# A change to a kernel

A Trainium2 kernel in Tile. Each change is traced through the code before it is run; then its result is given, and at the end why.

## The inputs

From the reference program:

~~~python
D_MODEL = 1024
BATCH = 1
SEQ = 2048
DEPTH = 1
D_PLE = 256
GRID_W = 64
D_SSM = 512
SSM_GROUP = 16
N_SSM_GROUPS = D_SSM // SSM_GROUP
SSM_STATE = 64
DT_MIN = 1e-3
DT_MAX = 1e-1
D_NA = 512
NA_HEADS = 8
NA_HEAD_DIM = D_NA // NA_HEADS
NA_ROWS_MAX = 8
NA_COLS = 16
D_MIX = D_SSM + D_NA
D_IN_PROJ = 2 * D_SSM + 4 * D_NA
EPS = 1e-6
kernel_name = "hybrid_s5_natten_sandwich_ple_encoder"
_drawn_inputs = setup_inputs
def setup_inputs(seed: int = 0) -> dict:
    key = jax.random.key(seed)
    ks = jax.random.split(key, 24)
    f32 = jnp.float32
    G, P, H = N_SSM_GROUPS, SSM_STATE, SSM_GROUP
    nrm = lambda kk, shape, s: jax.random.normal(kk, shape, f32) * s
    n_idx = jnp.arange(P, dtype=f32)
    return {
        "x": nrm(ks[0], (BATCH, SEQ, D_MODEL), 1.0),
        "p": nrm(ks[1], (DEPTH, BATCH, SEQ, D_PLE), 1.0),
        "norm_pre": 1.0 + nrm(ks[2], (DEPTH, D_MODEL), 0.02),
        "norm_post": 1.0 + nrm(ks[3], (DEPTH, D_MODEL), 0.02),
        "w_in": nrm(ks[4], (DEPTH, D_MODEL, D_IN_PROJ), D_MODEL ** -0.5),
        "ssm_a_re": -0.5 + nrm(ks[5], (DEPTH, 2, G, P), 0.01),
        "ssm_a_im": math.pi * n_idx + nrm(ks[6], (DEPTH, 2, G, P), 0.01),
        "ssm_log_dt": jax.random.uniform(ks[7], (DEPTH, 2, G), f32,
                                         minval=math.log(DT_MIN), maxval=math.log(DT_MAX)),
        "ssm_b_re": nrm(ks[8], (DEPTH, 2, G, P, H), H ** -0.5),
        "ssm_b_im": nrm(ks[9], (DEPTH, 2, G, P, H), H ** -0.5),
        "ssm_c_re": nrm(ks[10], (DEPTH, 2, G, H, P), P ** -0.5),
        "ssm_c_im": nrm(ks[11], (DEPTH, 2, G, H, P), P ** -0.5),
        "ssm_d": nrm(ks[12], (DEPTH, G, H), 1.0),
        "w_glu": nrm(ks[13], (DEPTH, D_SSM, D_SSM), D_SSM ** -0.5),
        "b_glu": nrm(ks[14], (DEPTH, D_SSM), 0.01),
        "na_rpb": nrm(ks[15], (DEPTH, NA_HEADS, 2 * NA_ROWS_MAX - 1, 2 * NA_COLS - 1), 0.02),
        "w_out": nrm(ks[16], (DEPTH, D_MIX, D_MODEL), D_MIX ** -0.5),
        "w_ple": nrm(ks[17], (DEPTH, D_PLE, D_MODEL), D_PLE ** -0.5),
        "ple_norm": 1.0 + nrm(ks[18], (DEPTH, D_MODEL), 0.02),
        "w_ple_gate": nrm(ks[19], (DEPTH, D_MODEL, D_MODEL), D_MODEL ** -0.5),
    }
def setup_inputs(seed=0):
    import zlib
    import numpy as np
    out = dict(_drawn_inputs(seed))
    spreads = {}
    factors = {'norm_post': 15.007,
     'ssm_a_re': 200.0,
     'b_glu': 8.0,
     'na_rpb': 8.0,
     'ple_norm': 110.069,
     'ssm_b_re': 2.847,
     'ssm_b_im': 2.842,
     'ssm_c_re': 2.823,
     'ssm_c_im': 2.821}
    for name, (base, spread) in spreads.items():
        noise = np.random.default_rng([zlib.crc32(name.encode()), seed]).standard_normal(out[name].shape)
        drawn = base * np.exp(spread * noise) if base else spread * noise
        out[name] = __import__('jax').numpy.asarray(drawn.astype(out[name].dtype))
    for name, factor in factors.items():
        out[name] = (out[name] * factor).astype(out[name].dtype)
    return out
~~~

## The kernel

This version passes the check below. Parts that the changes do not touch are left out, as marked.

~~~python
import itertools
import math
from contextlib import ExitStack
import numpy as np
import concourse.bass as bass
import concourse.tile as tile
from concourse import mybir
F32 = mybir.dt.float32
F32R = mybir.dt.float32r
I32 = mybir.dt.int32
AF = mybir.ActivationFunctionType
ALU = mybir.AluOpType
PSUM = bass.MemoryType.PSUM
DRAM = bass.MemoryType.DRAM
S = 2048
DM = 1024
KT = DM // 128
G = 32
H = 16
T = 8
FAC = T + 1
NTAB = T + 2
NCH = S // T
NPR = NCH // 2
FINE, COARSE = 16, NPR // 16
NROT = FINE + COARSE + 1
GB = 2
NB = G // GB
GD = 2 * GB
EPS = 1e-6
RATE = (8.9, 12.1)
STEPS = 64
# ... lines 33 to 37 left out
def ap_of(t, offset, dims):
    return bass.AP(t.tensor, t.offset + offset, dims)
class Layer:
    def __init__(self, ctx, tc, a):
        self.ctx, self.tc, self.nc, self.a = ctx, tc, tc.nc, a
    def rsqrt_small(self, pool, v, shape, tag):
# ... lines 44 to 48 left out
        nc.vector.tensor_scalar(r.bitcast(I32), i, -1, 0x5F3759DF, ALU.mult, ALU.add)
        for _ in range(3):
            nc.vector.tensor_mul(t, r, r)
            nc.vector.scalar_tensor_tensor(t, t, -0.5, v, ALU.mult, ALU.mult)
            nc.vector.scalar_tensor_tensor(r, t, 1.5, r, ALU.add, ALU.mult)
        return r
    def slot(self, tag, n, shape=(128, 4096), dt=F32):
        return self.xp.tile(list(shape), dt, tag=tag, name=n, bufs={"A": 5, "B": 2, "C": 1}[tag])
    class Ring:
        def __init__(self, slot, off, shape, n):
            self.size = math.prod(shape)
            self.views = [self.shaped(slot[:, off + i * self.size : off + (i + 1) * self.size], shape) for i in range(n)]
# ... lines 61 to 69 left out
            self.at = (self.at + 1) % len(self.views)
            return self.views[self.at]
    def setup(self):
        nc, tc, a, ctx = self.nc, self.tc, self.a, self.ctx
        self.const = ctx.enter_context(tc.tile_pool(name="const", bufs=1))
        self.dram = ctx.enter_context(tc.tile_pool(name="dram", bufs=1, space=DRAM))
        c = self.const
        self.ps = ctx.enter_context(tc.tile_pool(name="ps", bufs=1, space=PSUM))
# ... lines 78 to 83 stand in the diff
        self.u_scr = [d.tile([128, T, NCH], F32, name=f"u_scr{m}") for m in range(4)]
        self.y_scr = [d.tile([4, 128, T, 64], F32, name=f"y_scr{b}") for b in range(4)]
        self.q_scr = [d.tile([128, S], F32, name=f"q_scr{m}") for m in range(4)]
        self.kk_scr = [d.tile([128, S], F32, name=f"kk_scr{m}") for m in range(4)]
        self.v_scr = [d.tile([4, 4, 128, 128], F32, name=f"v_scr{m}") for m in range(4)]
        self.zn_scr = [d.tile([128, 4, 512], F32, name=f"zn_scr{b}") for b in range(4)]
        self.zs_scr = [d.tile([128, 4, 512], F32, name=f"zs_scr{b}") for b in range(4)]
        self.k_scr = [d.tile([H, GB, 240], F32, name=f"k_scr{n}") for n in range(NB)]
        self.tab_scr = d.tile([128, NB, NTAB, 2, GD], F32, name="tab_scr")
        self.rot_scr = d.tile([128, NB, 2, GD, NROT], F32, name="rot_scr")
        self.ys_scr = [d.tile([128, 4, 512], F32, name=f"ys_scr{b}") for b in range(4)]
        self.yn_scr = [d.tile([128, 4, 512], F32, name=f"yn_scr{b}") for b in range(4)]
# ... lines 96 to 101 stand in the diff
        self.xh.append(self.slot(th, f"xh{b}", (128, KT, 512), F32R))
        self.xl.append(self.slot(tl, f"xl{b}", (128, KT, 512), F32R))
        xl, xh = self.xl[b], self.xh[b]
        xt = a["xT"].rearrange("(k p) t -> p k t", p=128)
        for k in range(KT):
            xr = self.xs.tile([128, 512], F32, tag="xr", name="xr", bufs=4)
            nc.sync.dma_start(xr, xt[:, k, 512 * b : 512 * b + 512])
            g = self.gpre[:, k : k + 1]
            nc.scalar.activation(xh[:, k, :], xr, AF.Copy, scale=g)
            nc.vector.scalar_tensor_tensor(xl[:, k, :], xr, g, xh.bitcast(F32)[:, k, :], ALU.mult, ALU.subtract)
            if k % 2:
                yield
    def row_sums(self, b):
        nc = self.nc
        ss = self.xs.tile([128, 4, 2], F32, tag="ss", name="ss", bufs=2)
        for i, e in itertools.product(range(4), range(2)):
# ... lines 118 to 123 left out
        nc.vector.tensor_scalar(var, var, 1.0 / DM, EPS, ALU.mult, ALU.add)
        return self.rsqrt_small(self.xs, var, [128, 4], "rx")
    def row_scale(self, b, r):
# ... lines 127 to 132 left out
        nc.scalar.copy(self.rbc[:, 512 * b : 512 * b + 512], pb)
    def w_tiles(self, pool):
        return [pool.tile([128, KT, 128], F32R, tag=t, name=t) for t in ("wh", "wl")]
    def load_half(self, w, col, half, mul=1.0):
        nc = self.nc
        wh, wl = w
        sl = slice(4 * half, 4 * half + 4)
        wr = self.rp.tile([128, 4, 128], F32, tag="raw", name="wr", bufs=2)
        nc.sync.dma_start(wr, self.a["w_in"].rearrange("(k p) c -> p k c", p=128)[:, sl, col : col + 128])
        nc.scalar.mul(wh[:, sl], wr, mul)
        nc.vector.scalar_tensor_tensor(wl[:, sl], wr, mul, wh.bitcast(F32)[:, sl], ALU.mult, ALU.subtract)
    def load_w(self, col, pool=None, mul=1.0):
        w = self.w_tiles(pool or self.wp)
# ... lines 146 to 148 left out
    def dense(self, *args, **kw):
        return self.run_steps(self.dense_steps(*args, **kw))
    @staticmethod
    def run_steps(steps):
        while True:
            try:
                next(steps)
            except StopIteration as e:
                return e.value
    def dense_steps(self, w, b, banks=4, tag=None):
        nc = self.nc
        wh, wl = w
        ps = self.bank(banks) if tag is None else self.tagged(tag)
        n = 0
        for k in range(KT):
            for st, mv in ((wh, self.xh[b]), (wh, self.xl[b]), (wl, self.xh[b])):
                nc.tensor.matmul(ps, st[:, k, :], mv[:, k, :], start=n == 0, stop=n == 3 * KT - 1)
                n += 1
                yield
        return ps
    def bank(self, n=3):
        self.nbank = (self.nbank + 1) % n
        return self.tagged(("pm", "pm", "pm", "pv")[self.nbank])
    def tagged(self, t):
        return self.ps.tile([128, 512], F32, tag=t, name="pd", bufs={"pm": 3, "pv": 1}.get(t, 2))
    def ps2(self, tag):
        return self.ps.tile([128, 512], F32, tag=tag, name="p_" + tag, bufs=2)
    def project(self, col, evac, out=None):
        w = self.load_w(col, mul=0.125 if 1024 <= col < 1536 else 1.0)
        for b in range(4):
            ps = self.dense(w, b)
            if b == 0 and out is not None:
                with self.tc.issue_after(self.last_pe()):
                    self.ssm_out(*out)
            evac(b, ps, self.rbc[:, 512 * b : 512 * b + 512])
    def start(self):
        nc, a = self.nc, self.a
        w = [self.w_tiles(self.xs if m == 2 else self.wp) for m in range(3)]
        x = self.load_x(0)
        for half in range(2):
            for m in range(3):
# ... lines 190 to 192 left out
                if m != 1:
                    next(x, None)
# ... lines 195 to 201 left out
        for b in range(4):
            if b < 3:
                self.run_steps(self.load_x(b + 1))
            r = self.row_sums(b)
            ps = []
            for m in range(3):
                ps.append(self.dense(w[m], b, tag=("pv", "qk", "qk")[m] if b % 2 else "pm"))
# ... lines 209 to 212 left out
    def ev_u(self, m):
        def f(b, ps, rb):
            nc = self.nc
            t = self.ev.tile([128, T, 64], F32, tag="ev", name="ev_u")
            nc.vector.tensor_mul(
                t[:, ::-1, :], ps.rearrange("p (c t) -> p t c", t=T), rb.rearrange("p (c t) -> p t c", t=T)
            )
            nc.sync.dma_start(self.u_scr[m][:, :, 64 * b : 64 * b + 64], t)
        return f
    def ev_z(self, scr, m, mul):
        def f(b, ps, rb):
            nc = self.nc
            t = self.ev.tile([128, 512], F32, tag="ev", name="ev_z")
            nc.vector.scalar_tensor_tensor(t, ps, mul, rb, ALU.mult, ALU.mult)
# ... lines 227 to 233 stand in the diff
            nc = self.nc
            t = self.ev.tile([128, 512], F32, tag="ev", name="ev_q")
            v = lambda z: z.rearrange("p (r j c) -> p j r c", j=4, c=16)
            nc.vector.tensor_mul(t.rearrange("p (j r c) -> p j r c", j=4, c=16), v(ps), v(rb))
            nc.sync.dma_start(self.q_scr[m][:, 512 * b : 512 * b + 512], t)
        return f
    def rotated(self, t, ps, rb):
# ... lines 241 to 244 left out
    def rot_rows(self, b):
        for lo in (0, 4):
            row = (8 * b + lo - 4) % 32
            yield slice(64 * lo, 64 * lo + 256), slice(64 * row, 64 * row + 256)
    def ev_k(self, m):
        def f(b, ps, rb):
# ... lines 251 to 253 left out
            for s, d in self.rot_rows(b):
                nc.sync.dma_start(self.kk_scr[m][:, d], t[:, s])
        return f
    def ev_v(self, m):
        def f(b, ps, rb):
# ... lines 259 to 261 left out
            w3 = lambda x: ap_of(x, 56, [list(x.ap[0]), [64, 8], [-56, 2], [1, 8]])
# ... lines 263 to 268 left out
            nc.scalar.copy(vt, pt.rearrange("p (i c) -> p i c", i=4))
            v = self.v_scr[m].rearrange("i j p d -> i p j d")
# ... lines 271 to 273 left out
    def ssm_tables(self):
# ... lines 275 to 277 left out
        p, c = self.gt, self.st
# ... lines 279 to 283 left out
        nc.sync.dma_start(ld, ap_of(a["log_dt"], 0, [[0, 128], [1, N]]))
# ... lines 285 to 287 left out
        E.tensor_scalar(nsgn, sgn, -1.0, 1.0, ALU.mult, ALU.mult)
# ... lines 289 to 296 left out
        nc.scalar.activation(rot[:, :, 0, :, NROT - 1], w(t1), AF.Exp, scale=2.0 * T)
        E.tensor_mul(phi, dt, ai)
        E.tensor_scalar(k, phi, 1.0 / TWO_PI, MAGIC, ALU.mult, ALU.add)
        E.tensor_scalar(k, k, MAGIC, 1.0, ALU.subtract, ALU.mult)
# ... lines 301 to 303 left out
        for cc in (c1, c2, c3):
            E.tensor_scalar(t1, k, -cc, 1.0, ALU.mult, ALU.mult)
# ... lines 306 to 310 left out
        V.tensor_scalar(ab, phi, -1.0, None, ALU.mult)
        V.tensor_max(ab, ab, phi)
        nc.scalar.activation(cos, ab, AF.Sin, scale=-1.0, bias=hpi)
# ... lines 314 to 316 left out
        rpt = lambda k0, n, ri: ap_of(tab, (k0 * 2 + ri) * GD, [list(tab.ap[0]), [NTAB * 2 * GD, NB], [0, n], [1, GD]])
# ... lines 318 to 323 left out
        E.tensor_scalar(w(nre), one(1, 0), -1.0, 1.0, ALU.add, ALU.mult)
# ... lines 325 to 336 left out
        E.tensor_scalar(one(FAC, 1), w(t1), sgn, 1.0, ALU.mult, ALU.mult)
        def cmul(src, by, dst, n, ent, rpt):
            if n > 2:
                cmul(src, by, dst, 2, ent, rpt)
                return cmul(src + 2, by, dst + 2, n - 2, ent, rpt)
            t = [p.tile([128, NB, 2, GD], F32, tag=f"cm{i}", name=f"cm{i}")[:, :, 0:n, :] for i in range(4)]
            for o, x, y in zip(t, (0, 1, 0, 1), (0, 1, 1, 0)):
                E.tensor_mul(o, ent(src, n, x), rpt(by, n, y))
# ... lines 345 to 348 left out
        E.tensor_scalar(ent(0, T + 1, 1), ent(0, T + 1, 1), sgn, 1.0, ALU.mult, ALU.mult)
        nc.sync.dma_start(self.tab_scr, tab)
        rent = lambda k0, n, ri: rot[:, :, ri, :, k0 : k0 + n].rearrange("p n g k -> p n k g")
        rrpt = lambda k0, n, ri: ap_of(rot, ri * GD * NROT + k0,
# ... lines 353 to 357 left out
        for ri, x in enumerate((cos, sin)):
            E.tensor_scalar(rot[:, :, ri, :, 1], w(x), 1.0, 1.0, ALU.mult, ALU.mult)
# ... lines 360 to 363 left out
        cmul(1, 8, 9, 4, rent, rrpt)
        cmul(5, 8, 13, 3, rent, rrpt)
        cmul(8, 8, FINE + 1, 1, rent, rrpt)
        for n in (1, 2, 4):
            cmul(FINE + 1, FINE + n, FINE + n + 1, min(n, COARSE - 1 - n), rent, rrpt)
        E.tensor_scalar(rot[:, :, 1, :, :], rot[:, :, 1, :, :], sgn, 1.0, ALU.mult, ALU.mult)
        nc.sync.dma_start(self.rot_scr, rot)
# ... lines 371 to 376 stand in the diff
        tab = w.tile([128, NTAB, 2, GD], F32, tag="tab", name="tab", bufs=2)
        nc.sync.dma_start(tab, self.tab_scr[:, n])
        rt = w.tile([128, 2, GD, NROT], F32, tag="rt", name="rt", bufs=2)
        nc.sync.dma_start(rt, self.rot_scr[:, n])
        raw = w.tile([128, 4, GD, H], F32, tag="raw", name="raw", bufs=1)
        nc.sync.dma_start(raw, a["bc"][:, n])
        sh = [128, GD, H]
# ... lines 384 to 386 left out
        E.tensor_mul(y1, raw[:, 0], bc(0))
        E.tensor_mul(y2, raw[:, 1], bc(1))
        E.tensor_add(y1, y1, y2)
        nc.vector.stream_shuffle(y2, y1, SWAP)
        E.tensor_scalar(raw[:, 2:4], raw[:, 2:4], self.nsgn, 1.0, ALU.mult, ALU.mult)
        et = w.tile([128, GD, T, H], F32, tag="et", name="et", bufs=1)
        gt = w.tile([128, GD, T + 1, H], F32, tag="gt", name="gt", bufs=2)
        tmp = w.tile([128, GB, T + 1, H], F32, tag="gtmp", name="gtmp", bufs=1)
        def gen(out, x1, x2, d, k0, step, cnt):
            sel = slice(GB * d, GB * d + GB)
            sh4 = [128, GB, cnt, H]
            co = lambda ri: ap_of(tab, k0 * 2 * GD + ri * GD + GB * d,
                                  [list(tab.ap[0]), [1, GB], [step * 2 * GD, cnt], [0, H]])
# ... lines 400 to 405 left out
        gen(et, y1, y2, 0, 0, 1, T)
        gen(et, y1, y2, 1, T - 1, -1, T)
        gen(gt, raw[:, 2], raw[:, 3], 0, 0, 1, T + 1)
        gen(gt, raw[:, 2], raw[:, 3], 1, T, -1, T + 1)
        ru = w.tile([128, 2, GD, COARSE, FINE], F32, tag="ru", name="ru", bufs=2)
        rt2 = w.tile([128, GD, COARSE, FINE], F32, tag="gtmp", name="rt2", bufs=1)
        fine = lambda ri: rt[:, ri, :, 0:FINE].unsqueeze(2).to_broadcast([128, GD, COARSE, FINE])
        coarse = lambda ri: rt[:, ri, :, FINE : FINE + COARSE].unsqueeze(3).to_broadcast([128, GD, COARSE, FINE])
# ... lines 414 to 419 left out
        pw = self.ps2("qk")
        for i in range(GD):
            nc.tensor.transpose(pw[:, 128 * i : 128 * i + 128], et[:, i].rearrange("p t h -> p (t h)"), self.ident)
        win = w.tile([128, GD, 128], F32, tag="win", name="win", bufs=2)
        nc.scalar.copy(win, pw.rearrange("p (g s) -> p g s", g=GD))
        pk = self.ps2("qk")
        kal = self.ev.tile([H, GB, 240], F32, tag="ev", name="kal")
        for g in range(GB):
# ... lines 428 to 430 left out
            nc.tensor.matmul(pg[:, 112:240], y1[:, g, :], gt[:, g, :T, :].rearrange("p t h -> p (t h)"),
                             start=False, stop=g == GB - 1, skip_group_check=True)
        nc.scalar.copy(kal, pk[0:H, 0 : 240 * GB].rearrange("p (g x) -> p g x", g=GB))
        for g in range(GB):
            col = GB * n + g
            nc.vector.scalar_tensor_tensor(kal[:, g, 112:128], self.ident[0:H, 0:H], self.dcol[:, col : col + 1],
                                           kal[:, g, 112:128], ALU.mult, ALU.add)
        m = w.tile([128, GB, 128], F32, tag="m", name="m", bufs=2)
        nc.sync.dma_start(self.k_scr[n], kal)
        nc.sync.dma_start(m, ap_of(self.k_scr[n], 0, [[16, T], [GB * 240, H], [240, GB], [1, 128]]))
        return tab, rt, ru, win, gt, m
    def ssm_scan(self, n, tab, rt, ru, win, gt, m):
# ... lines 443 to 450 left out
        rev = lambda t, base: ap_of(t, base + NCH - 1, [list(t.ap[0]), [-1, NCH]])
        for d in range(2):
# ... lines 453 to 456 left out
            nc.scalar.copy(x[:, GB * d : GB * d + GB, 1:], pv.rearrange("p (g c) -> p g c", g=GB))
# ... lines 458 to 461 left out
        def times(src, re, im, op, n=NPR, out=None):
            sw, t = new("sw")[:, :, 0:n], new("t")[:, :, 0:n] if out is None else out
            V.stream_shuffle(sw, src, SWAP)
            V.tensor_mul(t, src, re)
# ... lines 466 to 468 left out
        step = lambda ri, n: tab[:, T, ri, :].unsqueeze(2).to_broadcast([128, GD, n])
        V.tensor_add(two, two, times(one, step(0, NPR), step(1, NPR), ALU.add))
        v = times(two, f3(ru[:, 0]), f3(ru[:, 1]), ALU.subtract)
        for i in range(GD):
            V.tensor_tensor_scan(v[:, i], rt[:, 0, i, NROT - 1 : NROT].to_broadcast([128, NPR]), v[:, i], 0.0, ALU.mult, ALU.add)
        times(v, f3(ru[:, 0]), f3(ru[:, 1]), ALU.add, out=two)
        nx = NPR - 1
        V.tensor_add(one[:, :, 1:], one[:, :, 1:], times(two[:, :, 0:nx], step(0, nx), step(1, nx), ALU.add, nx))
        return n, m, u, gt, x, rev
    def ssm_out(self, n, m, u, gt, x, rev):
        nc, w = self.nc, self.sw
        py = self.ps2("qk")
        for g in range(GB):
# ... lines 482 to 484 left out
            nc.tensor.matmul(o, gt[:, GB + g, :T, :].rearrange("p t h -> p (t h)"), rev(x, (GB + g) * (NCH + 1)),
# ... lines 486 to 488 left out
        for g in range(GB):
            gg = GB * n + g
            for b in range(4):
                nc.sync.dma_start(
                    self.y_scr[b][gg // 8, 16 * (gg % 8) : 16 * (gg % 8) + 16].rearrange("h t c -> t h c"),
                    y[:, g, 64 * b : 64 * b + 64],
                )
    def phase1(self):
        tc, nc = self.tc, self.nc
        self.es1 = es = ExitStack()
        P = lambda name, bufs, **kw: es.enter_context(tc.tile_pool(name=name, bufs=bufs, **kw))
        self.st = P("st", 1)
        self.rbc = self.st.tile([128, S], F32, name="rbc")
        self.wp = P("wp", 2)
        self.ev = P("ev", 3)
        with tc.tile_pool(name="xs", bufs=1) as self.xs, tc.tile_pool(name="gt", bufs=1) as self.gt:
# ... lines 505 to 509 left out
        jobs += [(2560 + 128 * m, self.ev_z(self.zn_scr, m, 0.5)) for m in range(4)]
        jobs.append((512, self.ev_z(self.zs_scr, 0, 0.25)))
        with tc.tile_pool(name="sw", bufs=1) as self.sw:
# ... lines 513 to 517 left out
        self.rt = self.ctx.enter_context(tc.tile_pool(name="rt", bufs=1, side="right"))
        tail = P("tail", 1)
        ws = [self.load_w(512 + 128 * m, tail if m == 3 else None) for m in range(1, 4)]
        self.tail = [(w, self.ev_z(self.zs_scr, m + 1, 0.25)) for m, w in enumerate(ws)]
        for b in range(2):
            for _ in self.zs(b):
                pass
    def zs(self, b):
        for w, ev in self.tail:
            ps = yield from self.dense_steps(w, b, 3)
            ev(b, ps, self.rbc[:, 512 * b : 512 * b + 512])
    def glu_weights(self):
# ... lines 530 to 566 stand in the diff
                for k in range(4):
                    for st, mv in ((self.wgh, gh), (self.wgh, gl), (self.wgl, gh)):
                        nc.tensor.matmul(ps, st[:, k, 128 * m : 128 * m + 128], mv[:, k, :], start=n == 0, stop=n == 11)
# ... lines 570 to 581 stand in the diff
        s5 = self.rt.tile([128, 4096], F32, tag="P", name="na4", bufs=1)
        s6 = self.rt.tile([128, 4096], F32, tag="D", name="na5", bufs=1)
        self.b_bm = R(s1, 0, (2, 3, 512), 1) + R(s2, 0, (2, 3, 512), 1)
        self.b_q, self.b_y = R(s1, 3072, (512,), 2), R(s2, 3072, (512,), 2)
        self.b_k, self.b_v = R(s3, 0, (1024,), 2), R(s3, 2048, (8, 128), 2)
        self.b_s, self.b_zn = R(s4, 0, (512,), 6), R(s4, 3072, (512,), 2)
        self.b_pt = R(s5, 0, (2048,), 2) + R(s6, 0, (2048,), 2)
    def na_units(self):
        nc, a = self.nc, self.a
        unit = 0
        for blocks in ((1, 2), (3, 0)):
            for hp in range(4):
                kind = None
                for n, i in enumerate(blocks):
                    it = (0, 1, 1, 2)[i]
                    kt = (1, None, None, 0)[i]
# ... lines 598 to 629 stand in the diff
        n, rows = (512, ((0, 16),)) if kt is None else (384, ((8 * kt, 8), (8 - 4 * kt, 4)))
        at = 0
        for r0, nr in rows:
            for par in range(2):
                own = slice(64 * par, 64 * par + 64)
                kk = k[own]
                mv = ap_of(kk, max(16 * (j - 1), 0) + 64 * r0,
# ... lines 637 to 639 left out
        for par in range(2):
            s = self.b_s()[:, 0:n]
            mn, sm, rs = (c.tile([128, 1], F32, tag=t, name=t, bufs=8) for t in ("mn", "sm", "rs"))
            nc.vector.tensor_tensor_reduce(out=s, in0=ps[par][:, 0:n], in1=bm[:, par, (0, 1, 1, 2)[j], 0:n], scale=-1.0,
                                           scalar=3e38, op0=ALU.add, op1=ALU.min, accum_out=mn)
            nc.scalar.activation(s, s, AF.Exp, bias=mn, scale=-1.0, accum_out=sm)
            nc.vector.reciprocal(rs, sm)
            nc.gpsimd.tensor_scalar(s, s, rs, 1.0, ALU.mult, ALU.mult)
            out.append(s)
        return out
    def turn(self, j, ss, pts, kt):
        nc = self.nc
        for s, pT in zip(ss, pts):
            pt = self.ps2("pt")
            n = 512 if kt is None else 384
            for x in range(0, n, 128):
                nc.tensor.transpose(pt[:, x : x + 128], s[:, x : x + 128], self.ident)
            nc.scalar.copy(pT[:, n * j : n * j + n], pt[:, 0:n])
    def weigh(self, po, jk, v, pts, kt, first, last):
        (qa, ha), (qb, hb) = ((0, 1), (3, 1)) if jk == 3 else ((jk, int(jk > 0)), (jk + 1, 0))
        n, wide = (512, 2) if kt is None else (384, 1)
        at = lambda q, h: n * q + 128 * wide * h
        for rb in range(wide):
            for par in range(2):
                own = slice(64 * par, 64 * par + 64)
                pw = po[own]
                o = ap_of(pw, 128 * qa, [list(pw.ap[0]), [128 * (qb - qa), 2], [1, 128]])
                pT = pts[par]
                mv = ap_of(pT, at(qa, ha) + 128 * rb, [list(pT.ap[0]), [at(qb, hb) - at(qa, ha), 2], [1, 128]])
                self.nc.tensor.matmul(o, v[:, 4 * (rb if kt is None else kt) + jk, own], mv,
                                      start=first and rb == 0, stop=last and rb == wide - 1, skip_group_check=True)
    def weigh_rest(self, po, j, v, pts, kt):
        for par in range(2):
            own = slice(64 * par, 64 * par + 64)
            self.nc.tensor.matmul(po[own, 128 * j : 128 * j + 128], v[:, 4 - 4 * kt + j, own],
# ... lines 675 to 681 stand in the diff
        def turn(t):
            if 0 <= t < STEPS:
                u, j, ss, pp = st[t]
                run(self.turn, j, ss, pp, u[6])
# ... lines 686 to 692 stand in the diff
                    st[t] = (u, j, self.scores(j, u[1], u[2], u[4], u[6]), pts)
# ... lines 694 to 700 stand in the diff
                    run(self.weigh, self.po, (j - 1) % 4, v, pp, kt, n == 1, False)
                    if kt is not None:
                        for jj in js[0 if n == 1 else n : n + 1]:
                            run(self.weigh_rest, self.po, jj, v, pp, kt)
                if n == 3:
# ... lines 706 to 736 stand in the diff
        for es, k in itertools.product(halves, range(nk)):
            for n, (st, mv) in enumerate(((xh, wh), (xh, wl), (xl, wh))):
                for e in es:
                    nc.tensor.matmul(ps[e], st[:, k, :], mv[k][:, 512 * e : 512 * e + 512],
                                     start=k == 0 and n == 0, stop=k == nk - 1 and n == 2)
                    yield
    def rstd_rows(self, srcs, junk, tag, mul=None):
        nc, p = self.nc, self.mp
        n = len(srcs)
        w = DM // n
        ss = p.tile([128, n], F32, tag=tag + "ss", name=tag + "ss", bufs=2)
        for e, src in enumerate(srcs):
            nc.scalar.activation(junk[:, w * e : w * e + w], src, AF.Square, accum_out=ss[:, e : e + 1])
        var = p.tile([128, 1], F32, tag=tag + "var", name=tag + "var", bufs=2)
        if n == 2:
            nc.vector.tensor_add(var, ss[:, 0:1], ss[:, 1:2])
        nc.vector.tensor_scalar(var, var if n == 2 else ss, 1.0 / DM, EPS, ALU.mult, ALU.add)
        r = self.rsqrt_small(p, var, [128, 1], tag)
# ... lines 755 to 794 stand in the diff
        order = [4 * i + t for i in (1, 2, 3, 0) for t in range(4)]
        beside = self.beside(order)
        self.attended = 0
        due = [0.0]
        def fill(t):
            due[0] += 2 * RATE[0 if t < STEPS // 2 + 4 else 1]
            while due[0] >= 1:
                due[0] -= 1
                with tc.issue_after(self.last_pe()):
                    next(beside, None)
        self.na_buffers()
        for _ in range(AHEAD):
# ... lines 807 to 816 stand in the diff
        self.e_t, self.e_th = R(s1, 0, (DM,), 2), R(s1, 2048, (DM,), 2)
        self.plen = self.slot("C", "plen")[:, 0:DM]
        nc.sync.dma_start(self.plen, ap_of(a["plen"], 0, [[0, 128], [1, DM]]))
        nxt = self.ple_in(order[0])
        for n, t in enumerate(order):
            cur = nxt
            if n < 15:
                nxt = self.ple_in(order[n + 1])
            self.ple_out(t, *cur, gw, pw, n == 15)
    def ple_in(self, t):
        nc, a = self.nc, self.a
        p = self.mp
        h1 = self.e_h1()
        xt = p.tile([128, DM], F32, tag="y", name="xt", bufs=2)
        nc.sync.dma_start(h1, self.o_scr[t])
        pr = self.e_pr()
        ph, pl = (p.tile([128, 2, 128], F32R, tag="th", name=n, bufs=4) for n in ("ph", "pl"))
        nc.sync.dma_start(pr, a["pT"].rearrange("(k p) t -> p k t", p=128)[:, :, 128 * t : 128 * t + 128])
        nc.scalar.copy(ph, pr)
        nc.vector.tensor_sub(pl, pr, ph.bitcast(F32))
        hh, hl = (p.tile([128, KT, 128], F32R, tag=n, name=n, bufs=2) for n in ("yh", "yl"))
        r = self.rstd_rows([h1], xt, "rm")
        nc.sync.dma_start(xt, a["x"][128 * t : 128 * t + 128, :])
        nc.vector.scalar_tensor_tensor(h1, h1, r, self.npost, ALU.mult, ALU.mult)
        nc.vector.tensor_add(h1, h1, xt)
        for q in range(2):
# ... lines 843 to 847 left out
            nc.scalar.copy(hh[:, 4 * q : 4 * q + 4], p4)
            nc.vector.tensor_sub(hl[:, 4 * q : 4 * q + 4], p4, hh.bitcast(F32)[:, 4 * q : 4 * q + 4])
        return h1, ph, pl, hh, hl
    def ple_out(self, t, h1, ph, pl, hh, hl, gw, pw, last):
        nc, a, p = self.nc, self.a, self.mp
        pe = [self.ps2("qk") for e in range(2)]
        self.run_steps(self.mm_tok(pe, ph, pl, *pw))
        e_ = self.e_t()
        r = self.rstd_rows(pe, e_, "re", mul=0.5)
        for e in range(2):
            sl = slice(512 * e, 512 * e + 512)
            nc.vector.scalar_tensor_tensor(e_[:, sl], pe[e], r, self.plen[:, sl], ALU.mult, ALU.mult)
        pg = [self.bank(4) for e in range(2)]
        self.run_steps(self.mm_tok(pg, hh, hl, *gw, halves=((0,), (1,)) if last else ((0, 1),)))
        th = self.e_th()
        for e in range(2):
            sl = slice(512 * e, 512 * e + 512)
            nc.scalar.activation(th[:, sl], pg[e], AF.Tanh, scale=0.5)
            nc.vector.scalar_tensor_tensor(th[:, sl], th[:, sl], 1.0, e_[:, sl], ALU.add, ALU.mult)
            if last:
                nc.vector.tensor_add(th[:, sl], th[:, sl], h1[:, sl])
                nc.sync.dma_start(a["out"][128 * t : 128 * t + 128, sl], th[:, sl])
        if not last:
            nc.gpsimd.tensor_add(th, th, h1)
            nc.sync.dma_start(a["out"][128 * t : 128 * t + 128, :], th)
# ... lines 873 to 876 left out
IN_ORDER = ["x", "xT", "pT", "gpre", "npost", "plen", "w_in", "w_glu", "b_glu", "w_out", "w_ple", "w_gate",
            "a_re", "a_im", "log_dt", "bc", "ssm_d", "bias", "ident", "sgn"]
def biases(rpb):
    out = np.full((4, 2, 3, 3, 128, 512), -BIG, np.float32)
    for it, i in enumerate((0, 1, 3)):
        for jt, j in enumerate((0, 1, 3)):
            qr, qc = (8 * i + np.arange(128) // 16)[:, None], (16 * j + np.arange(128) % 16)[:, None]
            r0, c0 = np.clip(qr - 4, 0, 24), np.clip(qc - 8, 0, 48)
            r = np.concatenate([np.stack(np.meshgrid(np.arange(2), x, np.arange(16), indexing="ij"), -1).reshape(-1, 3)
                                for x in ((np.arange(8, 16), np.arange(4, 8)), (np.arange(16),),
                                          (np.arange(8), np.arange(8, 12)))[it]])
            half, rr, cc = r.T
# ... lines 889 to 891 left out
            out[:, :, it, jt][:, :, at[0], at[1]] = rpb[:, (kr - qr + 7)[at], (kc - qc + 15)[at]].reshape(4, 2, -1)
    return np.ascontiguousarray(out.transpose(0, 2, 4, 1, 3, 5))
def lay_out(inp):
    f = lambda v: np.ascontiguousarray(v)
    z = {k: np.asarray(v) for k, v in inp.items()}
    st = lambda re, im: np.stack([re.reshape(4, 16, *re.shape[1:]), im.reshape(4, 16, *im.shape[1:])], 1).reshape(
# ... lines 898 to 901 left out
    a_re, a_im = (gdo(z[k][0]).T for k in ("ssm_a_re", "ssm_a_im"))
# ... lines 903 to 906 left out
    return {
        "x": f(z["x"][0]), "xT": f(z["x"][0].T), "pT": f(z["p"][0, 0].T),
        "gpre": f(z["norm_pre"][0].reshape(8, 128).T), "npost": f(z["norm_post"][0]), "plen": f(z["ple_norm"][0]),
        "w_in": f(z["w_in"][0]), "w_glu": f(z["w_glu"][0]), "b_glu": f(z["b_glu"][0].reshape(4, 128).T),
        "w_out": f(z["w_out"][0]), "w_ple": f(z["w_ple"][0]), "w_gate": f(z["w_ple_gate"][0]),
# ... lines 912 to 930 left out
~~~

## The check

Each version is built for the chip and then run in the instruction-level simulator with its race detector on. The run must end, and the outputs must be finite and agree with the reference within bounds. A version can fail by a data race, a semaphore race, a deadlock, NaN or inf, wrong values, a read of memory that it has not written, or a refusal by the build. The simulator fills memory that was never written with NaN and refuses most reads of bytes that still belong to an earlier tile. Tile gives a tile its slot at its first write; tiles of one tag take their slots in the order in which the code first writes them, while other ready work may be reordered; a deadlock over slots is found when the kernel is built.

## Change 1, to the kernel above

~~~diff
--- before.py
+++ after.py
@@ -78,6 +78,7 @@
         self.xp = ctx.enter_context(tc.tile_pool(name="xp", bufs=1))
         self.rp = ctx.enter_context(tc.tile_pool(name="rp", bufs=1))
         self.nbank = -1
+        self.step, self.stores = None, []
         self.ident = c.tile([128, 128], F32, name="ident")
         self.gpre = c.tile([128, KT], F32, name="gpre")
         d = self.dram
@@ -96,6 +97,25 @@
         self.o_scr = [d.tile([128, DM], F32, name=f"o_scr{t}") for t in range(16)]
     def last_pe(self):
         return next(i for i in reversed(self.nc.cur_bb.bb.instructions) if i.engine == mybir.EngineType.PE)
+    def load(self, out, in_):
+        if self.step is None:
+            self.nc.sync.dma_start(out, in_)
+        else:
+            with self.tc.issue_after(self.last_of(mybir.EngineType.SP)):
+                self.nc.sync.dma_start(out, in_)
+    def store(self, out, in_, then=lambda: None):
+        if self.step is None:
+            self.nc.sync.dma_start(out, in_)
+            then()
+        else:
+            self.stores.append((self.step, out, in_, then))
+    def flush(self, step):
+        while self.stores and self.stores[0][0] < step:
+            _, out, in_, then = self.stores.pop(0)
+            self.load(out, in_)
+            then()
+    def last_of(self, engine):
+        return next(i for i in reversed(self.nc.cur_bb.bb.instructions) if i.engine == engine)
     def load_x(self, b):
         nc, a = self.nc, self.a
         th, tl = ("AA", "AA", "AB", "BC")[b]
@@ -227,7 +247,7 @@
             th = self.ev.tile([128, 512], F32, tag="ev", name="ev_th")
             nc.scalar.activation(th, t, AF.Tanh, scale=0.5 / mul)
             nc.vector.scalar_tensor_tensor(t, th, 1.0, t, ALU.add, ALU.mult)
-            nc.sync.dma_start(scr[b][:, m], t)
+            self.store(scr[b][:, m], t)
         return f
     def ev_q(self, m):
         def f(b, ps, rb):
@@ -371,6 +391,8 @@
         self.nsgn = nsgn
         self.dcol = c.tile([H, G], F32, name="dcol")
         nc.sync.dma_start(self.dcol, a["ssm_d"])
+        self.bg = c.tile([128, 4], F32, name="bg")
+        nc.sync.dma_start(self.bg, a["b_glu"])
     def ssm_gen(self, n):
         nc, a, w = self.nc, self.a, self.sw
         E = nc.gpsimd
@@ -530,37 +552,62 @@
         nc, a = self.nc, self.a
         w = self.slot("B", "glu_w").bitcast(F32R)
         self.wgh, self.wgl = (w[:, o : o + 2048].rearrange("p (k c) -> p k c", k=4) for o in (0, 2048))
-        for k in range(4):
-            wr = self.rp.tile([128, 512], F32, tag="raw", name="raw", bufs=2)
-            nc.sync.dma_start(wr, a["w_glu"][128 * k : 128 * k + 128, :])
-            nc.scalar.copy(self.wgh[:, k], wr)
-            nc.vector.tensor_sub(self.wgl[:, k], wr, self.wgh.bitcast(F32)[:, k])
-        bg = self.const.tile([128, 4], F32, name="bg")
-        nc.sync.dma_start(bg, a["b_glu"])
         self.bgh = self.const.tile([128, 4], F32, name="bgh")
-        nc.vector.tensor_scalar(self.bgh, bg, 0.5, None, ALU.mult)
+        nc.vector.tensor_scalar(self.bgh, self.bg, 0.5, None, ALU.mult)
+        rows = [(a["w_glu"][128 * k : 128 * k + 128, :], self.wgh[:, k], self.wgl[:, k]) for k in range(4)]
+        yield from self.pieces(rows)
+    def pieces(self, rows):
+        nc = self.nc
+        raws = []
+        for n, (src, h, l) in enumerate(itertools.chain(rows, [(None,) * 3] * 2)):
+            if src is not None:
+                r = self.rp.tile([128, 512], F32, tag="raw", name="raw", bufs=2)
+                self.load(r, src)
+                raws.append((r, h, l))
+            if n >= 1:
+                if n > 1 or src is None:
+                    yield
+            if len(raws) == 2 or (src is None and raws):
+                r, h, l = raws.pop(0)
+                nc.scalar.copy(h, r)
+                nc.vector.tensor_sub(l, r, h.bitcast(F32))
+    def beside_of(self, steps, pieces, every):
+        for n, _ in enumerate(steps):
+            if n % every == every - 1:
+                next(pieces, None)
+            yield
+        for _ in pieces:
+            pass
     def glu_buffers(self):
         x = self.slot("A", "glu_x")
-        self.g_set = [x[:, o : o + 1024].rearrange("p (k c) -> p k c", k=4) for o in (0, 1024, 2048)]
-    def glu(self, b):
+        g, gh, gl = (x[:, o : o + 1024].rearrange("p (k c) -> p k c", k=4) for o in (0, 1024, 2048))
+        self.g_sets = [(g, gh.bitcast(F32R), gl.bitcast(F32R))]
+    def glu_more_buffers(self):
+        p = self.mp
+        g = p.tile([128, 4, 256], F32, tag="y", name="g", bufs=2)
+        self.g_sets.append((g, *(p.tile([128, 4, 256], F32R, tag=n, name="g" + n, bufs=2) for n in ("yh", "yl"))))
+        zs = [p.tile([128, 2, 512], F32, tag=n, name="zs", bufs=2) for n in ("o", "o", "y", "yh")]
+        self.zs_ring = itertools.cycle([z[:, e] for z in zs for e in range(2)])
+    def glu_in(self, b, t):
+        nc = self.nc
+        g, gh, gl = self.g_sets[t // 4]
+        self.load(g.rearrange("p k (t c) -> p k t c", t=4), self.y_scr[b][:, :, t : t + 4].rearrange("k p t c -> p k t c"))
+        nc.scalar.copy(gh, g)
+        nc.vector.tensor_sub(gl, g, gh.bitcast(F32))
+        return g, gh, gl
+    def zs_in(self, b):
+        zs = [next(self.zs_ring) for m in range(4)]
+        for m in range(4):
+            self.load(zs[m], self.zs_scr[b][:, m])
+        return zs
+    def glu(self, blocks, first, pieces):
         nc, p = self.nc, self.mp
-        zs = [p.tile([128, 2, 512], F32, tag="o", name="zs", bufs=2) for _ in range(2)]
-        for e in range(2):
-            nc.sync.dma_start(zs[e], self.zs_scr[b][:, 2 * e : 2 * e + 2])
-        for t in (0, 4):
-            if t:
-                g = p.tile([128, 4, 256], F32, tag="y", name="g", bufs=2)
-                gh, gl = (p.tile([128, 4, 256], F32R, tag=n, name="g" + n, bufs=2) for n in ("yh", "yl"))
-            else:
-                g, gh, gl = self.g_set
-                gh, gl = gh.bitcast(F32R), gl.bitcast(F32R)
-            nc.sync.dma_start(g.rearrange("p k (t c) -> p k t c", t=4), self.y_scr[b][:, :, t : t + 4].rearrange("k p t c -> p k t c"))
-            nc.scalar.copy(gh, g)
-            nc.vector.tensor_sub(gl, g, gh.bitcast(F32))
-            v = [z.rearrange("p m (c t) -> p m t c", t=T)[:, :, t : t + 4] for z in zs]
-            for e in range(2):
-                ge = g[:, 2 * e : 2 * e + 2].rearrange("p m (t c) -> p m t c", t=4)
-                nc.gpsimd.tensor_mul(v[e], v[e], ge)
+        parts = [(b, t) for b in blocks for t in (0, 4)]
+        nxt, zn = first, self.zs_in(blocks[0])
+        for i, (b, t) in enumerate(parts):
+            g, gh, gl = nxt
+            if t == 0:
+                zs = zn
             for m in range(4):
                 ps = self.bank()[:, 0:256]
                 n = 0
@@ -570,12 +617,18 @@
                         n += 1
                         if n % 2:
                             yield
+                if m == 0 and i + 1 < len(parts):
+                    nxt = self.glu_in(*parts[i + 1])
+                    if t:
+                        zn = self.zs_in(parts[i + 1][0])
+                next(pieces, None)
+                v = zs[m].rearrange("p (c t) -> p t c", t=T)[:, t : t + 4]
+                nc.gpsimd.tensor_mul(v, v, g[:, m].rearrange("p (t c) -> p t c", t=4))
                 th = p.tile([128, 256], F32, tag="th", name="th", bufs=4)
                 nc.scalar.activation(th, ps, AF.Tanh, scale=0.5, bias=self.bgh[:, m : m + 1])
-                vm = v[m // 2][:, m % 2]
-                nc.vector.scalar_tensor_tensor(vm, th.rearrange("p (t c) -> p t c", t=4), 1.0, vm, ALU.add, ALU.mult)
-        for e in range(2):
-            nc.sync.dma_start(self.ys_scr[b][:, 2 * e : 2 * e + 2], zs[e])
+                nc.vector.scalar_tensor_tensor(v, th.rearrange("p (t c) -> p t c", t=4), 1.0, v, ALU.add, ALU.mult)
+                if t:
+                    self.store(self.ys_scr[b][:, m], zs[m])
     def na_buffers(self):
         R = self.Ring
         s1, s2, s3, s4 = (self.slot("A", f"na{n}") for n in range(4))
@@ -598,32 +651,34 @@
                     if it != kind:
                         bm, kind = self.b_bm(), it
                         nk = 512 if it == 1 else 384
-                        nc.sync.dma_start(bm[:, :, :, 0:nk], a["bias"][hp, it][:, :, :, 0:nk])
+                        self.load(bm[:, :, :, 0:nk], a["bias"][hp, it][:, :, :, 0:nk])
                     q, k, v, zn = self.b_q(), self.b_k(), self.b_v(), self.b_zn()
-                    nc.sync.dma_start(q, self.q_scr[hp][:, 512 * i : 512 * i + 512])
+                    self.load(q, self.q_scr[hp][:, 512 * i : 512 * i + 512])
                     for lo, rows in ((0, slice(i - 1, i + 1)),) if i else ((0, slice(3, 4)), (1, slice(0, 1))):
                         c = slice(512 * rows.start, 512 * rows.stop)
-                        nc.sync.dma_start(k[:, 512 * lo : 512 * lo + c.stop - c.start], self.kk_scr[hp][:, c])
-                    if it == 1:
-                        nc.sync.dma_start(v, self.v_scr[hp][i - 1 : i + 1].rearrange("i j p d -> p (i j) d"))
-                    else:
-                        nc.sync.dma_start(v[:, 4 * kt : 4 * kt + 4], self.v_scr[hp][0 if i == 0 else 2].rearrange("j p d -> p j d"))
-                        vl = v[:, 4 - 4 * kt : 8 - 4 * kt]
-                        rest = self.v_scr[hp][3][:, 64 * kt : 64 * kt + 64].rearrange("j p d -> p j d")
-                        nc.sync.dma_start(vl[0:64, 1:4], rest[:, 0:3])
-                        nc.sync.dma_start(vl[64:128, 1:4], rest[:, 1:4])
-                        nc.sync.dma_start(vl[0:64, 0:1], rest[:, 0:1])
-                        nc.sync.dma_start(vl[64:128, 0:1], rest[:, 3:4])
-                    nc.sync.dma_start(zn, self.zn_scr[i][:, hp])
+                        self.load(k[:, 512 * lo : 512 * lo + c.stop - c.start], self.kk_scr[hp][:, c])
+                    def rest(i=i, hp=hp, kt=kt, v=v, zn=zn):
+                        if kt is None:
+                            self.load(v, self.v_scr[hp][i - 1 : i + 1].rearrange("i j p d -> p (i j) d"))
+                        else:
+                            self.load(v[:, 4 * kt : 4 * kt + 4], self.v_scr[hp][0 if i == 0 else 2].rearrange("j p d -> p j d"))
+                            vl = v[:, 4 - 4 * kt : 8 - 4 * kt]
+                            src = self.v_scr[hp][3][:, 64 * kt : 64 * kt + 64].rearrange("j p d -> p j d")
+                            self.load(vl[0:64, 1:4], src[:, 0:3])
+                            self.load(vl[64:128, 1:4], src[:, 1:4])
+                            self.load(vl[0:64, 0:1], src[:, 0:1])
+                            self.load(vl[64:128, 0:1], src[:, 3:4])
+                        self.load(zn, self.zn_scr[i][:, hp])
                     js = [(unit + j) % 4 for j in range(4)]
                     unit += 1
                     def done(po, zn=zn, hp=hp, i=i, n=n):
                         y = self.b_y()
                         t4 = lambda x: x.rearrange("p (r j c) -> p j r c", j=4, c=16)
                         nc.vector.tensor_mul(t4(y), po.rearrange("p (j r c) -> p j r c", j=4, c=16), t4(zn))
-                        nc.sync.dma_start(self.yn_scr[i][:, hp], y)
-                        self.attended += n
-                    yield js, q, k, v, bm, done, kt
+                        def stored():
+                            self.attended += n
+                        self.store(self.yn_scr[i][:, hp], y, stored)
+                    yield js, q, k, v, bm, done, kt, rest
     def scores(self, j, q, k, bm, kt):
         nc, c = self.nc, self.const
         ps, out = [self.ps2("qk") for _ in range(2)], []
@@ -675,7 +730,8 @@
                                   pts[par][:, 384 * j + 256 : 384 * j + 384], start=False, stop=False, skip_group_check=True)
     def attention(self, fill):
         units = self.na_units()
-        st, pe = {}, [None]
+        st = {}
+        unit = next(units)
         def run(f, *args):
             with self.tc.issue_after(self.last_pe()):
                 f(*args)
@@ -686,7 +742,7 @@
         def score(t):
             if t < STEPS:
                 if t % 4 == 0:
-                    self.unit = next(units), [self.b_pt() for _ in range(2)]
+                    self.unit = unit, [self.b_pt() for _ in range(2)]
                 u, pts = self.unit
                 j = u[0][t % 4]
                 with self.tc.issue_after(self.last_pe()):
@@ -694,7 +750,7 @@
         def product(t):
             if 0 <= t < STEPS:
                 n = t % 4
-                (js, _, _, v, _, done, kt), j, _, pp = st.pop(t)
+                (js, _, _, v, _, done, kt, _), j, _, pp = st.pop(t)
                 if n == 0:
                     self.po = self.ps.tile([128, 512], F32, tag="pv", name="po", bufs=1)
                 else:
@@ -706,31 +762,33 @@
                     run(self.weigh, self.po, j, v, pp, kt, False, True)
                     done(self.po)
         for t in range(0, STEPS + 4, 2):
+            self.step = t
+            self.flush(t)
+            if t % 4 == 0 and t < STEPS:
+                unit[7]()
             turn(t - 2)
             score(t)
             product(t - 4)
             product(t - 3)
             turn(t - 1)
             score(t + 1)
+            if t % 4 == 0:
+                unit = next(units, None)
             fill(t)
-    def split_rows(self, src, k, h, l):
-        nc = self.nc
-        for e in range(2):
-            sl = slice(512 * e, 512 * e + 512)
-            r = self.rp.tile([128, 512], F32, tag="raw", name="raw", bufs=2)
-            nc.sync.dma_start(r, src[128 * k : 128 * k + 128, sl])
-            nc.scalar.copy(h[:, sl], r)
-            nc.vector.tensor_sub(l[:, sl], r, h.bitcast(F32)[:, sl])
-    def out_weights(self, src, slots):
-        hs, ls = [], []
-        for k2, t in enumerate(slots):
-            t = t.bitcast(F32R)
-            for e in range(2):
-                h, l = (t[:, DM * n : DM * n + DM] for n in (2 * e, 2 * e + 1))
-                self.split_rows(src, 2 * k2 + e, h, l)
-                hs.append(h)
-                ls.append(l)
-        return hs, ls
+        self.flush(STEPS + 4)
+        self.step = None
+    def out_weights(self, src, slots, hs, ls):
+        def rows():
+            for k2, t in enumerate(slots):
+                t = (self.slot(t, f"wo{k2}") if isinstance(t, str) else t).bitcast(F32R)
+                for e in range(2):
+                    h, l = (t[:, DM * n : DM * n + DM] for n in (2 * e, 2 * e + 1))
+                    hs.append(h)
+                    ls.append(l)
+                    for sl in (slice(0, 512), slice(512, DM)):
+                        k = 128 * (2 * k2 + e)
+                        yield src[k : k + 128, sl], h[:, sl], l[:, sl]
+        return self.pieces(rows())
     def mm_tok(self, ps, xh, xl, wh, wl, halves=((0, 1),)):
         nc = self.nc
         nk = len(wh)
@@ -755,40 +813,55 @@
         if mul is not None:
             nc.vector.tensor_scalar(r, r, mul, None, ALU.mult)
         return r
-    def mix_tile(self, t, banks):
-        nc, a, p = self.nc, self.a, self.mp
+    def mix_in(self, t):
+        nc, p = self.nc, self.mp
         i, c = t // 4, 128 * (t % 4)
         y = p.tile([128, KT, 128], F32, tag="y", name="y", bufs=2)
         for n, scr in enumerate((self.ys_scr[i], self.yn_scr[i])):
-            nc.sync.dma_start(y[:, 4 * n : 4 * n + 4], scr[:, :, c : c + 128])
+            self.load(y[:, 4 * n : 4 * n + 4], scr[:, :, c : c + 128])
         yh = p.tile([128, KT, 128], F32R, tag="yh", name="yh", bufs=2)
         yl = p.tile([128, KT, 128], F32R, tag="yl", name="yl", bufs=2)
         nc.scalar.copy(yh, y)
         nc.vector.tensor_sub(yl, y, yh.bitcast(F32))
-        ps = [self.bank(banks) for e in range(2)]
-        yield from self.mm_tok(ps, yh, yl, self.woh, self.wol)
-        o = p.tile([128, DM], F32, tag="o", name="o", bufs=2)
-        nc.scalar.copy(o[:, 0:512], ps[0])
-        nc.vector.tensor_copy(o[:, 512:], ps[1])
-        nc.sync.dma_start(self.o_scr[t], o)
+        return yh, yl
+    def mix_tiles(self, tiles, banks):
+        nc, p = self.nc, self.mp
+        nxt = self.mix_in(tiles[0])
+        for n, t in enumerate(tiles):
+            yh, yl = nxt
+            ps = [self.bank(banks) for e in range(2)]
+            steps = self.mm_tok(ps, yh, yl, self.woh, self.wol, halves=((0,), (1,)))
+            for _ in range(8):
+                next(steps)
+                yield
+            if n + 1 < len(tiles):
+                nxt = self.mix_in(tiles[n + 1])
+            yield from steps
+            o = p.tile([128, DM], F32, tag="o", name="o", bufs=2)
+            nc.vector.tensor_copy(o[:, 0:512], ps[0])
+            nc.scalar.copy(o[:, 512:], ps[1])
+            self.store(self.o_scr[t], o)
     def beside(self, order):
         tc, nc, a = self.tc, self.nc, self.a
         yield from self.zs(2)
-        self.glu_weights()
         self.glu_buffers()
-        yield from self.zs(3)
+        first = self.glu_in(1, 0)
+        yield from self.beside_of(self.zs(3), self.glu_weights(), 12)
+        self.flush(STEPS + 4)
         self.es1.close()
         self.mp = self.ctx.enter_context(tc.tile_pool(name="mp", bufs=1, reuse_waits="tile"))
-        for b in (1, 2, 3, 0):
-            yield from self.glu(b)
+        self.glu_more_buffers()
         self.npost = self.mp.tile([128, DM], F32, name="npost")
-        self.nc.sync.dma_start(self.npost, ap_of(a["npost"], 0, [[0, 128], [1, DM]]))
-        self.woh, self.wol = self.out_weights(
-            a["w_out"], [self.slot("B", "wo0"), self.slot("C", "wo1"), self.slot("A", "wo2"), self.slot("B", "wo3")])
+        self.load(self.npost, ap_of(a["npost"], 0, [[0, 128], [1, DM]]))
+        self.woh, self.wol = [], []
+        pieces = self.out_weights(a["w_out"], ("B", "C", "A", "B"), self.woh, self.wol)
+        yield from self.glu((1, 2, 3, 0), first, itertools.islice(pieces, 14))
+        for _ in pieces:
+            yield
+            yield
         while self.attended < 4:
             yield
-        for t in order[:8]:
-            yield from self.mix_tile(t, 3)
+        yield from self.mix_tiles(order[:8], 3)
     def phase23(self):
         tc, nc, a = self.tc, self.nc, self.a
         R = self.Ring
@@ -807,10 +880,10 @@
             next(beside)
         self.attention(fill)
         self.run_steps(beside)
-        gw = self.out_weights(a["w_gate"], [self.slot("A", f"wg{n}") for n in range(4)])
-        pw = self.out_weights(a["w_ple"], [self.rt.tile([128, 4096], F32, tag="P", name="wp", bufs=1)])
-        for t in order[8:]:
-            self.run_steps(self.mix_tile(t, 4))
+        gw, pw = ([], []), ([], [])
+        self.run_steps(self.out_weights(a["w_gate"], [self.slot("A", f"wg{n}") for n in range(4)], *gw))
+        self.run_steps(self.out_weights(a["w_ple"], [self.rt.tile([128, 4096], F32, tag="P", name="wp", bufs=1)], *pw))
+        self.run_steps(self.mix_tiles(order[8:], 4))
         s0 = self.rt.tile([128, 4096], F32, tag="D", name="p3", bufs=1)
         s1 = self.slot("B", "p3e")
         self.e_h1, self.e_pr = R(s0, 0, (DM,), 3), R(s0, 3072, (2, 128), 2)
~~~

### Trace

1. The diff by hunk.
 - `setup`: `step`, `stores`; new `load`, `store`, `flush`, `last_of`. While `step` is set, every load gets an edge behind the last traced SP instruction.
 - `ev_z`: the store goes through `self.store`.
 - `ssm_tables`: `self.bg` is loaded early, in `st`.
 - `glu_weights`: becomes a generator over `pieces`; tag `raw` has 2 slots.
 - `glu_buffers`, `glu_more_buffers`: set 0 lies in `glu_x` (tag A); set 1 and a ring of zs views lie in `mp` tags `y`, `yh`, `yl`, `o`.
 - `glu`: runs 8 parts, prefetches the next part, and takes one piece per `m`.
 - `na_units`, `attention`: unit prefetch, `rest`, deferred stores.
 - `out_weights`: lazy rows on tags B, C, A, B.
 - `mix_in`, `mix_tiles`: prefetch, and halves in turn.
 - `beside`: w_out pieces run inside `glu` through `islice(pieces, 14)`.
 - `phase23`: the new calling forms.

2. Deferred stores. Does a deferred `ev_z` store outlive its pool? `self.flush(STEPS + 4)` precedes `self.es1.close()`, and every queued step is below 68, so all are issued. `attended` is raised only by `stored()`, right after the yn store is traced, so a `mix_in` that follows `while self.attended < 4` reads after the write. The ys stores are in the same FIFO list. For order[0] = tile 4 (block 1), the ys stores were queued much earlier than the yn stores with n == 1, so popping in order puts them first. This closes.

3. `pieces` by hand. At n=0 row 0 is loaded. At n=1 row 1 is loaded, nothing yields, and row 0 is converted. At n=2 row 2 is loaded and the generator yields. So call 1 loads rows 0, 1, 2 and converts row 0. Call k (k > 1) resumes after its yield, converts row k-1, then loads row k+1. Row 2 takes the slot of row 0, whose conversion is already traced, so two `raw` slots suffice as long as every conversion can run. For w_glu (4 rows) the last conversion comes after the yield at n=4; `beside_of` drains the rest. All of `wgh`, `wgl` is written before `glu`. This closes.

4. Who holds the A slots? `slot` gives `"A": 5, "B": 2, "C": 1`. `load_x` uses "AA", "AA", "AB", "BC": A holds xh0, xl0, xh1, xl1, xh2; B holds xl2, xh3; C holds xl3. Phase 23 then asks A for `na0` to `na3` and `glu_x`, five tiles. The `na` tiles carry q, k, v, bias, scores and y until the last attention unit. `glu_x` carries `g_sets[0]`, used by every part with t == 0. All five A slots are occupied until either attention or the t == 0 parts end.

5. Who holds B? `glu_w` takes one and is read by every glu matmul up to part 7. `wo0` takes the other, after `zs(3)` has finished with xh3. `wo1` takes C after xl3. Rows 0 to 7 of w_out therefore have homes.

6. When are `wo2` (A) and `wo3` (B) first written? `rows()` makes two k-blocks per slot with two halves each, four rows per slot: wo0 rows 0–3, wo1 rows 4–7, wo2 rows 8–11, wo3 rows 12–15. The first write of `wo2` is `nc.scalar.copy(h, r)` of row 8, in call 9 by step 3. `glu` makes one call per `m`, four per part: part 0 has calls 1–4, part 1 calls 5–8, part 2 calls 9–12, part 3 calls 13–16. The limit of 14 lets call 9 through. It comes at part i=2, m=0, block 2, t=0.

7. Is `glu_x` released by then? `nxt = self.glu_in(*parts[i + 1])` at i=3 loads part 4 (block 3, t=0) into `g_sets[0]`, and at i=5 part 6 (block 0, t=0). Both are traced after call 9 and use the same tile `glu_x`. A release depends on all accessors, so `glu_x` is freed only after part 6. `wo2` cannot get an A slot before that, or before the attention tiles end.

8. Could the scheduler let the blocked conversion wait while later glu work goes ahead? Call 9 converts row 8 (blocked on A), then loads row 10. `raw` has 2 slots, held by rows 8 and 9; row 10 needs row 8's release, which needs row 8's conversion. So the load of row 10 is blocked. It was issued by `self.load`. If `self.step` is set, the next load has an edge behind it by `issue_after(self.last_of(mybir.EngineType.SP))`, and so has every later one, among them the load of part 4 into `glu_x`.

9. Is `self.step` set at that point? `fill` runs inside `attention`. Before part 2, `beside` passes zs(2) and zs(3), 3 × 24 = 72 yields each, then two parts of 4 × 6 = 24 yields: 192 in all. At 2 × 8.9 = 17.8 per loop trip this is reached near trip 11, t about 22, less any lead from AHEAD. The lead would need to be no smaller than 192 to escape, and even then part 4 would have to precede attention. The total of `fill` is about 700 yields, so the glu parts fall well inside the 68 steps. AHEAD's value is in lines left out.

10. The cycle in full: the copy of row 8 into `wo2` waits for an A slot; that slot waits for `glu_x`'s release; the release waits for `glu_in` of part 4; its load waits behind the load of row 10; that load waits for the `raw` slot of row 8; that slot waits for row 8's copy. The other way to an A slot, the end of attention, is shut too: q, k, v and zn loads of later units also queue behind the load of row 10 on SP. No reordering escapes, since the edges are explicit.

11. The same shape occurs again on B. Call 13 converts row 12 into `wo3`, which needs `glu_w`'s slot (or `wo0`'s, live through the mix). `glu_w` is read by parts 3 to 7, and the load of row 14 blocks the SP chain in front of the load of part 5 at i=4.

12. Remaining places. `zs_ring` has eight views for four per block; reuse at block i+2 follows the traced stores and tile dependencies. `glu_in` at part i+1 writes the other set, whose last reads in part i-1 are already traced. GpSimd's `tensor_mul` has SBUF operands only. `ph` bank use in `mix_tiles` takes two `pm`-type banks as before. None of these fails earlier.

13. Forecast: the strongest fault is the slot cycle of step 10. It depends on printed counts (5 A slots, 2 `raw` slots, call 9 before part 4's load) and on explicit SP edges, so it holds on every schedule. It should be met when the kernel is built, ahead of any value or race question.

Verdict before the run: it deadlocks (chance of passing: 5 in 100).

### Result

The version deadlocked.

~~~text
DeadlockException: Deadlock detected!
Tile p3_9916 (needed by I-9924, InstDMACopy from kernel.py::907) is waiting for a slot of tag 'D' of pool 'rt' (bufs=1); all of that tag's slots are held by na5_5628.
Tile plen_9918 (needed by I-9919, InstDMACopy from kernel.py::892) is waiting for a slot of tag 'C' of pool 'xp' (bufs=1); all of that tag's slots are held by wo1_6526.
Tile wo2_6691 (needed by I-6809, InstTensorCopy from kernel.py::572) is waiting for a slot of tag 'A' of pool 'xp' (bufs=5); all of that tag's slots are held by glu_x_5967, na0_5623, na1_5624, na2_5625, na3_5626.
Tile raw_6811 (needed by I-6812, InstDMACopy from kernel.py::105) is waiting for a slot of tag 'raw' (without tag= or offset=, a tile's tag is its name) of pool 'rp' (bufs=2); all of that tag's slots are held by raw_6692, raw_6787.
If the tiles on a line above must be live at the same time, raise bufs= for their tag or give some of them another tag.
  line 1000, in kernel: with tile.TileContext(nc, schedule_with_timeline_sim=True) as tc, ExitStack() as ctx:
~~~

## Trying a fix

Steps 6 to 10 found it: `wo2_6691` waits on tag 'A' behind `glu_x_5967` and na0 to na3, while `raw_6811` waits behind `raw_6692` and `raw_6787`. The limit 14 sets it off. A limit of 8 ends with `wo1`, and also cures step 11's `wo3`.

~~~diff
--- before.py
+++ after.py
@@ -856,5 +856,5 @@
         self.woh, self.wol = [], []
         pieces = self.out_weights(a["w_out"], ("B", "C", "A", "B"), self.woh, self.wol)
-        yield from self.glu((1, 2, 3, 0), first, itertools.islice(pieces, 14))
+        yield from self.glu((1, 2, 3, 0), first, itertools.islice(pieces, 8))
         for _ in pieces:
             yield
~~~

Call 8 converts row 7 and loads row 9, so inside `glu` only `wo0` and `wo1` are written. Row 8's copy then follows every traced reader of `glu_x`, and row 12's copy every reader of `glu_w`; both slots can come free. The remaining eight pieces add yields before the mix, which gives the last ys stores more time to be flushed. The main risk is a race or a slot cycle in `mp` that the deadlock hid. Chance of passing: 80 in 100.

The patched version passed the check.

The pass confirms that the slot cycle is gone once the pieces inside `glu` stop at 8; the patched version was not run on a chip. The patch cures the fault and keeps the change. It gives up converting rows 8 to 13 beside `glu`. The hidden race or `mp` cycle that the forecast feared did not appear. The same limit covers `wo3`, though no run tested that place alone.

## Why change 1 failed

The deciding rule comes from the code's slot counts and its `issue_after` chain: a conversion that opens a new slot must not stand, through a chained load, in front of an access that the slot's holder still needs. Before the change, `out_weights` ran after all of `glu`, so every access to `glu_x` and `glu_w` was already traced, and the SP loads had no such edges.

On a chip. The build stops while the instructions are being ordered, so no program exists and nothing reaches a chip.

The trace in hindsight. The forecast before the run was right, and steps 6 to 10 decided it. Step 12 is false in "`mix_tiles` takes two `pm`-type banks as before": `self.mix_tiles(order[8:], 4)` cycles through four entries, the fourth being `pv`; `ph` is not used there. Step 2 goes too far in "queued much earlier than the yn stores with n == 1": the first of those stores, of unit 1, is queued at t = 10, and by step 9's count block 1's ys stores come near t = 18 to 22, unless `AHEAD` is near 100 or more. What counts is the fourth, of unit 7, queued at t = 34, so the step's conclusion holds. Step 9 left `AHEAD` open because its value is not printed. The message settles the point: counted from the diff, line 105, given for I-6812, is the branch of `load` that runs only while `self.step` is set. Step 11's second cycle, `wo3` against `glu_w`, is not named in the message. The patched version does not have it, since row 12 is converted only after `glu` has been traced.

To carry over. When weight loading is moved in beside other work and each load is chained behind the last one on its queue, find each piece that opens a new slot. Check that at least one tile holding a slot of that tag has no access left that must wait, directly or through the chain, for the next load that needs the blocked staging buffer.
